# A change to a kernel

A Trainium2 kernel in raw Bass. Each change is traced through the code before it is run; then its result is given, and at the end why.

## The inputs

From the reference program:

~~~python
D_MODEL = 1024
BATCH = 1
SEQ = 512
DEPTH = 2
PLE_DIM = 256
HEAD_DIM = 64
CHUNK = 128
A_HEADS = 4
A_WIDTH = A_HEADS * HEAD_DIM
B_HEADS = 6
B_WIDTH = B_HEADS * HEAD_DIM
RET_THETA = 10000.0
C_HEADS = 6
C_KV_HEADS = 2
C_GROUP = C_HEADS // C_KV_HEADS
C_WIDTH = C_HEADS * HEAD_DIM
C_KV_WIDTH = C_KV_HEADS * HEAD_DIM
WINDOW = 128
ROPE_THETA = 500000.0
ROPE_DIM = HEAD_DIM // 4
MIX_WIDTH = A_WIDTH + B_WIDTH + C_WIDTH
IN_SIZES = (A_WIDTH, A_WIDTH, B_WIDTH, B_WIDTH, B_WIDTH, B_WIDTH, C_WIDTH, C_KV_WIDTH, C_KV_WIDTH)
IN_WIDTH = 2 * A_WIDTH + 4 * B_WIDTH + C_WIDTH + 2 * C_KV_WIDTH
D_FF = ((8 * D_MODEL + 3 * 256 - 1) // (3 * 256)) * 256
EPS = 1e-6
NEG_INF = -1e30
kernel_name = 'hymba_style_gmlp_retention_swa_hybrid'
_drawn_inputs = setup_inputs
def setup_inputs(seed: int = 0) -> dict:
    key = jax.random.key(seed)
    ks = jax.random.split(key, 19)
    f32 = jnp.float32
    def nrm(k, shape, scale):
        return jax.random.normal(k, shape, f32) * scale
    def gain(k, shape):
        return 1.0 + 0.1 * jax.random.normal(k, shape, f32)
    return {
        'x': nrm(ks[0], (BATCH, SEQ, D_MODEL), 1.0),
        'p': nrm(ks[1], (DEPTH, BATCH, SEQ, PLE_DIM), 1.0),
        'norm_mix_pre': gain(ks[2], (DEPTH, D_MODEL)),
        'w_in': nrm(ks[3], (DEPTH, D_MODEL, IN_WIDTH), D_MODEL ** -0.5),
        'gmlp_ln_w': gain(ks[4], (DEPTH, A_WIDTH)),
        'gmlp_ln_b': nrm(ks[5], (DEPTH, A_WIDTH), 0.02),
        'gmlp_ws': nrm(ks[6], (DEPTH, A_HEADS, CHUNK, CHUNK), CHUNK ** -0.5),
        'gmlp_bs': 1.0 + nrm(ks[7], (DEPTH, A_HEADS, CHUNK), 0.1),
        'ret_gn_w': gain(ks[8], (DEPTH, B_WIDTH)),
        'attn_sinks': nrm(ks[9], (DEPTH, C_HEADS), 0.5),
        'w_out': nrm(ks[10], (DEPTH, MIX_WIDTH, D_MODEL), MIX_WIDTH ** -0.5),
        'norm_mix_post': gain(ks[11], (DEPTH, D_MODEL)),
        'norm_ffn_pre': gain(ks[12], (DEPTH, D_MODEL)),
        'w_ffn_in': nrm(ks[13], (DEPTH, D_MODEL, 2 * D_FF), D_MODEL ** -0.5),
        'w_ffn_out': nrm(ks[14], (DEPTH, D_FF, D_MODEL), D_FF ** -0.5),
        'norm_ffn_post': gain(ks[15], (DEPTH, D_MODEL)),
        'w_ple_gate': nrm(ks[16], (DEPTH, D_MODEL, D_MODEL), D_MODEL ** -0.5),
        'w_ple_proj': nrm(ks[17], (DEPTH, PLE_DIM, D_MODEL), PLE_DIM ** -0.5),
        'ple_norm': gain(ks[18], (DEPTH, D_MODEL)),
    }
def setup_inputs(seed=0):
    import zlib
    import numpy as np
    out = dict(_drawn_inputs(seed))
    spreads = {}
    factors = {'gmlp_ln_b': 6.022, 'attn_sinks': 3.251}
    for name, (base, spread) in spreads.items():
        noise = np.random.default_rng([zlib.crc32(name.encode()), seed]).standard_normal(out[name].shape)
        drawn = base * np.exp(spread * noise) if base else spread * noise
        out[name] = jnp.asarray(drawn.astype(out[name].dtype))
    for name, factor in factors.items():
        out[name] = (out[name] * factor).astype(out[name].dtype)
    return out
~~~

## The kernel

This version passes the check below. Parts that the changes do not touch are left out, as marked.

~~~python
import numpy as np
import concourse.bass as bass
from concourse import mybir
F32 = mybir.dt.float32
F32R = mybir.dt.float32r
BF16 = mybir.dt.bfloat16
I32 = mybir.dt.int32
ALU = mybir.AluOpType
ACT = mybir.ActivationFunctionType
AX = mybir.AxisListType
P = 128
D = 1024
S = 512
TILES = S // P
KD = D // P
HD = 64
A_HEADS = 4
B_HEADS = 6
C_HEADS = 6
C_KV = 2
BW = B_HEADS * HD
# ... lines 22 to 32 left out
GROUPS = {
    "ckv": (2 * AW + 5 * BW, 256),
    "qa": (2 * AW + 3 * BW, 2 * P),
    "qb": (2 * AW + 3 * BW + 2 * P, 2 * P),
    "qc": (2 * AW + 3 * BW + 4 * P, 2 * P),
    "bk": (2 * AW, BW),
    "bv": (2 * AW + BW, BW),
    "a": (0, 2 * AW),
    "bg": (2 * AW + 2 * BW, BW),
# ... lines 42 to 62 left out
    layer, s = divmod(g, NS)
    return (layer * (NS - NF + 1) + (s if s < FO0 else s - NF + 1)) % SLOTS
def plan_products():
    order = []
    for j in FAST:
        order += [(1, j), (5, j), (6, j)]
        order += [(7, j - 1)] if j > PLAIN else []
        order += [(3, j), (2, j)]
        order += [(4, j - 1)] if j > PLAIN else []
    return order + [(7, LAST), (4, LAST)]
PRODUCTS = plan_products()
OPERANDS = ["A11", "A12", "S1", "S3", "A22", "S2", "S4"]
LEFT = {1: "A11", 2: "A12", 3: "S4", 4: "A22", 5: "S1", 6: "S2", 7: "S3"}
RIGHT = {1: (0, 0), 2: (1, 0), 3: (1, 1)}
GATE = [1, 5, 6, 3, 7, 2, 4]
GLEFT = {1: "A11", 2: "A12", 3: "S4", 4: "A22", 5: "S1", 6: "S2", 7: "S3"}
GRIGHT = {1: "B11", 2: "B21", 3: "B22", 4: "T4", 5: "T1", 6: "T2", 7: "T3"}
USED_BY = {left: p for p, left in LEFT.items()}
COMBOS = ["S1", "S2", "S4", "S3"]
LOWS = ["A11", "S1", "S2", "S4"]
def plan_mixers():
    at = {}
    def put(u, *e):
        at.setdefault(u, []).append(e)
    for i in range(2 * len(TURNED)):
        put((6, 8, 10, 12, 16, 17)[i], "q_rope", i)
    put(8, "swa_T")
    for c in range(TILES):
        u = (13, 18, 23, 28)[c]
        put(u, "swa_cur", c)
        put(u + 1, "swa_prev", c)
        if c:
            put(u + 1, "swa_o", c - 1)
            put(u + 1, "swa_yhi", c - 1)
        put(u + 1, "swa_exp", c)
        if c:
            put(u + 1, "swa_ylo", c - 1)
        put(u + (2, 1, 2, 2)[c], "swa_norm", c)
        put(u + (5, 4, 4, 5)[c], "swa_mask", c)
        put(u + 5, "swa_PT", c)
    for name in ("swa_o", "swa_yhi", "swa_ylo"):
        put(35, name, TILES - 1)
    for c in range(TILES):
# ... lines 106 to 122 stand in the diff
    strips = {kind: [s for s in STRIPS if s[0] == kind] for kind, _, _ in STRIPS}
    ins, o, f, fo = (strips[kind] for kind in ("in", "out", "ffn", "fo"))
    ple = ("ple", None, 0)
    layer = 0
    def add(*e, lay=None):
        ev.append((layer if lay is None else lay, e))
    def mm(strip, m, lay=None):
        add("mm", strip, m, lay=lay)
    def close(strip):
        add("conv", SIDX[strip] + SLOTS)
    def tail(pair, renew, after):
        for m in range(TILES):
            mm(pair[0], m)
            if m >= 1:
                add(*renew, m - 1)
            if m >= 2:
                add("T", after, m - 2)
                if m == TILES - 1 and after == "ffn":
                    add("hraw", 0)
                    close(pair[0])
            if m >= 1 and after == "ffn":
                add("pre", after, m - 1)
            mm(pair[1], m)
            if after == "gate" and m == 1:
                add("ghi", "T1")
                add("glo", "T1")
    for e in (("T", "mix", 0), ("conv", 0), ("mm", ins[0], 0), ("T", "mix", 1), ("pre", "mix", 0), ("T", "mix", 2),
              ("evac", ins[0], 0), ("pre", "mix", 1), ("mm", ins[0], 1), ("T", "mix", 3), ("conv", 1), ("pre", "mix", 2),
              ("evac", ins[0], 1), ("mm", ins[0], 2), ("pre", "mix", 3), ("mm", ins[0], 3), ("evac", ins[0], 2),
              ("conv", 2), ("mm", ins[1], 0), ("evac", ins[0], 3), ("mm", ins[1], 1)):
        add(*e)
    close(ins[0])
    for layer in range(depth):
        at = plan_mixers()
        u = 4
        late = None
        for s in ins[1:]:
            for m in range(TILES):
                if u >= 6:
                    mm(s, m)
                for e in at.pop(u, ()):
                    add(*e)
# ... lines 165 to 182 left out
        add("ret_yT", TILES - 1)
# ... lines 184 to 372 left out
def build_trunk(nc, depth, x_in, p_t, pre_mix, w_in, ln_w, ln_b, ws_t, bs_t, gn_w, sinks, w_out,
                post_mix, pre_ffn, w_ffn_in, w_ffn_out, post_ffn, w_gate, w_ple, ple_norm,
                table, later, turns, out):
    KB = 1024
    BASE = (nc.sbuf_base + 31) // 32 * 32
    def place(name, shape, dt, kb):
        return nc.alloc_sbuf_tensor_at(name, shape, dt, offset=BASE + int(kb * KB))
    x = place("x", [P, TILES, D], F32, 0)
    h_hi = place("h_hi", [P, KD, S], F32R, 16)
    h_lo = place("h_lo", [P, KD, S], F32R, 32)
    T_hi = place("T_hi", [P, 4, 4, S // 2], F32R, 48)
    T_lo = place("T_lo", [P, 4, 4, S // 2], F32R, 64)
    mid_T = place("mid_T", [P, FCH - 12, S], F32R, 48)
    mid = place("mid", [P, FCH, S], F32, 80)
    mid_lo = place("mid_lo", [P, FCH, S], F32R, 80)
    T_sum = place("T_sum", [P, 4, 4, S // 2], F32, 64)
    ext_sum = place("ext_sum", [P, 3 * 512], F32, 130)
    h_raw = place("h_raw", [P, 2, 4, S // 2], F32, 116)
    ext_hi = place("ext_hi", [P, 3 * 512], F32R, 124)
    ext_lo = place("ext_lo", [P, 3 * 512], F32R, 130)
    w_sum = [place(f"w_sum{i}", [P, 2 * PIECE], F32, 172 + 8 * i) for i in range(SLOTS)]
    five = [place(f"five{i}", [P, 256], F32, 196 + i) for i in range(2)]
    silu_u = place("silu_u", [P, 256], F32, 198)
    one = place("one", [P, 256], F32, 199)
    two = place("two", [P, 256], F32, 220)
    raw = [place(f"raw{i}", [P, PIECE], F32, (136, 140, 144, 212, 216)[i]) for i in range(RAWS)]
    w_hi = [place(f"w_hi{i}", [P, 2 * PIECE], F32R, 148 + 8 * i) for i in range(SLOTS)]
    w_lo = [place(f"w_lo{i}", [P, 2 * PIECE], F32R, 172 + 8 * i) for i in range(SLOTS)]
    post_w = place("post_w", [P, D], F32, 196)
    mix_col = place("mix_col", [P, KD], F32, 204.21875)
    tab = place("tab", [P, TABLE_W], F32, 200)
    later_m = place("later_m", [P, P], I32, 204.75)
    tiny = place("tiny", [P, 216], F32, 203.34375)
    decay = place("decay", [P, TILES, 4, B_HEADS], F32, 204.25)
    gn_col = place("gn_col", [P, 3], F32, 204.625)
    lnw = place("lnw", [P, AW], F32, 205.75)
    lnb = place("lnb", [P, AW], F32, 206.75)
    silu_g = place("silu_g", [P, S], F32, 205.75)
    y_hi = place("y_hi", [P, KD, S], F32R, 48)
    still = place("still", [P, 512], BF16, 48)
    y_lo = place("y_lo", [P, KD, S], F32R, 64)
    bg = place("bg", [P, TILES, BW], F32, 80)
# ... lines 415 to 421 stand in the diff
    ptu = [place(f"ptu{i}", [P, C_HEADS, P], F32, (116, 54)[i]) for i in range(2)]
    q_raw = [place(f"q_raw{i}", [P, S], F32, 86 + 2 * i) for i in range(2)]
    q_turn = [place(f"q_turn{i}", [P, S], F32, (90, 69)[i]) for i in range(2)]
    cos_q = [place(f"cos_q{i}", [P, S], F32, (80, 84)[i]) for i in range(2)]
    sin_q = [place(f"sin_q{i}", [P, S], F32, (82, 67)[i]) for i in range(2)]
    ck = place("ck", [P, TILES, P], F32, 116)
    rope_a = place("rope_a", [P, BW], F32, 120.5)
    rope_b = place("rope_b", [P, BW], F32, 122)
    ret_oc = [place(f"ret_oc{c}", [P, BW], F32, (119, 116, 117.5, 50.5)[c]) for c in range(TILES)]
    ret_y = bk
    late_a = place("late_a", [P, BW], F32, 110)
    late_b = place("late_b", [P, BW], F32, 111.5)
    ret_sq = place("ret_sq", [P, BW], F32, 120.5)
    cT = place("cT", [P, 4, S], F32, 123.5)
    uv = place("uv", [P, TILES, 2 * AW], F32, 123.5)
    cv = place("cv", [P, TILES, 2, HD], F32, 207.75)
    dv = place("dv", [P, 2, 2, HD], F32, 210)
    wsT = place("wsT", [P, A_HEADS, P], F32, 134)
    vn = place("vn", [P, TILES, AW], F32, 110)
    vsq = place("vsq", [P, AW], F32, 115)
    state = place("state", [P, 3, P], F32, 196)
    upds = {"mix": place("upd", [P, D], F32, 92), "ffn": place("upd_f", [P, D], F32, 128)}
    xn = [place(f"xn{i}", [P, D], F32, 96 + 4 * i) for i in range(2)]
    junk = place("junk", [P, D], BF16, 104)
    junk_f = place("junk_f", [P, D], BF16, 132)
    pre_w = place("pre_w", [P, D], F32, 106)
    ple_n = place("ple_n", [P, TILES, D], F32, 64)
    gw = place("gw", [P, KD, 2, 512], F32, 80)
    gw_lo = place("gw_lo", [P, KD, 2, 512], F32R, 80)
    t1_sum = place("t1_sum", [P, 4, 512], F32, 48)
    t1_lo = place("t1_lo", [P, 4, 512], F32R, 48)
    t2_sum = [place(f"t2_sum{i}", [P, 2, 512], F32, (56, 112)[i]) for i in range(2)]
    b11_hi = place("b11_hi", [P, 4, 512], F32R, 136)
    t1_hi = place("t1_hi", [P, 4, 512], F32R, 212)
    raw_a, low_a = (place(f"{n}_a", [P, 6, 2, 4, P], t, 124)[:, 0:6:5] for n, t in (("raw", F32), ("low", F32R)))
    raw_b, low_b = (place(f"{n}_b", [P, 2, 2, 4, P], t, 116) for n, t in (("raw", F32), ("low", F32R)))
    kept = {5: place("kept5", [P, 2, 512], F32, 132),
            6: place("kept6", [P, 2, 512], F32, 60)}
    sig = {3: place("sig3", [P, 2, 512], F32, 196), 2: place("sig2", [P, 2, 512], F32, 124)}
    sig[7], sig[4] = kept[5], sig[3]
    b21_hi = place("b21_hi", [P, 4, 512], F32R, 48)
    junk_m = place("junk_m", [P, D], BF16, 56)
# ... lines 464 to 504 left out
    banks = [nc.alloc_psum_tensor(f"bank{i}", [P, 512], F32) for i in range(8)]
# ... lines 506 to 566 left out
    ret_T = sem("ret_T")
    ret_kT = sem("ret_kT")
    ret_sc = sem("ret_sc")
# ... lines 570 to 572 left out
    ret_state = sem("ret_state")
    ret_oread = sem("ret_oread")
# ... lines 575 to 579 left out
    y_lo_ready = sem("y_lo_ready")
    ws_ready = sem("ws_ready")
    gm_v = sem("gm_v")
# ... lines 583 to 630 left out
    dve_step = sem("dve_step")
# ... lines 632 to 636 left out
    for layer, e in schedule:
        if e[0] in ("swa_o", "ret_yT", "gmlp_yT"):
            order_yT += [(layer, e)] * (2 if e[0] == "gmlp_yT" else 1)
    def y_count(layer, e):
        return len(order_yT) - order_yT[::-1].index((layer, e))
    order_T = [(layer, *e[1:]) for layer, e in schedule if e[0] == "T"]
    def t_count(layer, stage, m, half=1):
        return 2 * order_T.index((layer, stage, m)) + half + 1
    order_h = [(*t, half) for t in order_T for half in range(2) if t[1] != "gate" or t[2] < 2 or half]
    def h_count(layer, stage, m, half=1):
# ... lines 647 to 655 left out
    def g_count(layer, p, t=1):
# ... lines 657 to 704 left out
        layer, stage, m = order_post[n - 1]
# ... lines 706 to 729 left out
    def operand(layer, name, j, n=512):
# ... lines 731 to 748 left out
        return mid_T[:, k - 12, :].rearrange("p (h t) -> p h t", h=2)
    def mid_free(layer, k):
        if k < 4:
            return mm_done, used_count(layer * NS + F0 + PLAIN - 1)
        return st_mm, st_count(layer, 2, LAST) if k < 12 else st_count(layer, 4, LAST)
    def group_final(gname):
        n = 1 if GROUPS[gname][1] == 256 else 2
        return ("in", gname, n - 1)
    def evac(layer, gname, m):
        return evac_act, layer * 4 * len(ACT_EVAC) + 4 * ACT_EVAC.index(gname) + m + 1
    def pieces(g):
        layer, (kind, name, i) = g // NS, STRIPS[g % NS]
        def view(w, k0, kn, c0, cn):
            return w[layer, k0 * P:(k0 + kn) * P, c0:c0 + cn].rearrange("(k p) c -> p k c", p=P)
        if kind == "in":
            c0, width = GROUPS[name]
            kn = KD // (1 if width == 256 else 2)
            return [view(w_in, i * kn + j * kn // 2, kn // 2, c0, width) for j in range(2)]
        if kind == "ffn":
            return [view(w_ffn_in, 0, KD, j * FF + i * P, P) for j in range(2)]
        w = {"out": w_out, "fo": w_ffn_out, "ple": w_ple}[kind]
        return [view(w, 2 * i + j, 1, 0, D) for j in range(2)]
    def piece_size(g):
        kind, name, _ = STRIPS[g % NS]
        return GROUPS[name][1] * (4 if GROUPS[name][1] == 256 else 2) if kind == "in" else PIECE
    QUARTERS = [slice(q * D // 4, (q + 1) * D // 4) for q in range(4)]
    def ends(layer, m):
        return layer == depth - 1 and m == TILES - 1
    def halves_of(layer, p, t):
        if p == 4 and t and layer == depth - 1:
            return slice(0, 256), slice(256, 512)
        return (slice(0, 512),)
    def in_parts(g, j):
        kind, name, i = STRIPS[g % NS]
        n = piece_size(g)
        if kind == "out" and 2 <= 2 * i + j < 5:
            return [(slice(0, n), gn_col[:, 2 * i + j - 2:2 * i + j - 1])]
        if kind != "in":
            return [(slice(0, n), None)]
        width = GROUPS[name][1]
        kn = n // width
        k0 = (i * 2 + j) * kn
        return [(slice(k * width, (k + 1) * width), mix_col[:, k0 + k:k0 + k + 1]) for k in range(kn)]
# ... lines 792 to 800 stand in the diff
            def load_x(m):
                sp.dma_start(x[:, m, :], x_in[m * P:(m + 1) * P, :]).then_inc(x_loaded[m], 16)
            sp.dma_start(tab[:, 0:P], table[:, 0:P]).then_inc(ident_loaded, 16)
            sp.dma_start(x[:, 0, 0:512], x_in[0:P, 0:512]).then_inc(x_first, 16)
            sp.dma_start(x[:, 0, 512:D], x_in[0:P, 512:D]).then_inc(x_loaded[0], 16)
            for g in range(depth * NS):
                layer, s = divmod(g, NS)
                if s == 0 and layer:
                    sp.wait_ge(g_mm, g_count(layer - 1, 3))
                if s == 3:
                    if layer:
                        sp.wait_ge(g_half, layer)
                        sp.wait_ge(g_late, layer)
                        sp.wait_ge(x_new, x_count(layer - 1, "ffn", 3))
                    sp.dma_start(wsT[:], ws_t[layer]).then_inc(ws_loaded, 16)
                    sp.dma_start(bs, bs_t[layer]).then_inc(params_loaded, 16)
                    sp.dma_start(snk, sinks[layer:layer + 1, :].partition_broadcast(P)).then_inc(params_loaded, 16)
                    sp.dma_start(gn_col[:], gn_w[layer]).then_inc(params_loaded, 16)
                    sp.dma_start(lnw[:], ln_w[layer:layer + 1, :].partition_broadcast(P)).then_inc(params_loaded, 16)
                    sp.dma_start(lnb[:], ln_b[layer:layer + 1, :].partition_broadcast(P)).then_inc(params_loaded, 16)
                if 3 <= s < 5:
                    i = s - 3
                    if layer:
                        sp.wait_ge(g_mm, g_count(layer - 1, 4))
                        sp.wait_ge(x_new, x_count(layer - 1, "gate", 3))
                    sp.dma_start(cos_q[i][:], turns[2 * i]).then_inc(turns_loaded[i], 16)
                    sp.dma_start(sin_q[i][:], turns[2 * i + 1]).then_inc(turns_loaded[i], 16)
                if s == SIDX[("ffn", None, 0)]:
                    sp.wait_ge(ret_o, (layer + 1) * TILES)
                    sp.dma_start(post_w[:], post_mix[layer:layer + 1, :].partition_broadcast(P)).then_inc(post_w_loaded, 16)
                    sp.dma_start(pre_w[:], pre_ffn[layer:layer + 1, :].partition_broadcast(P)).then_inc(pre_w_loaded, 16)
                if s == SIDX[("fo", None, 3)]:
                    sp.wait_ge(st_mid2, nth(layer, LAST))
                    sp.dma_start(post_w[:], post_ffn[layer:layer + 1, :].partition_broadcast(P)).then_inc(post_w_loaded, 16)
                if s == SIDX[("ple", None, 0)]:
                    sp.wait_ge(mm_done, used_count(layer * NS + SIDX[("fo", None, 5)]))
                    if layer + 1 < depth:
                        sp.dma_start(mix_col[:], pre_mix[layer + 1]).then_inc(mix_col_loaded, 16)
                    sp.dma_start(p_raw[:], p_t[layer].rearrange("(k p) t -> p k t", p=P)).then_inc(p_loaded, 16)
                if 6 <= s < 6 + len(TURNED):
                    for i in (2 * s - 12, 2 * s - 11):
                        b = i % 2
                        half = HD // 8 if i < 3 else HD // 2
# ... lines 844 to 890 left out
        def _(pe):
# ... lines 892 to 1051 left out
            def block_of(layer, strip, m):
# ... lines 1053 to 1061 left out
                elif kind == "out":
                    if i == 3:
                        if m < 2:
                            pe.wait_ge(*evac(layer, GNAMES[-1], 2 * m + 1))
                        if m == 2:
                            pe.wait_ge(y_lo_ready, y_count(layer, ("ret_yT", 3)))
                    need = {2: ("ret_yT", m), 3: ("swa_o", m), 1: ("ret_yT", m), 0: ("gmlp_yT",)}[i]
                    if m == 3:
                        need = ("gmlp_yT",)
                    pe.wait_ge(y_lo_ready, y_count(layer, need))
# ... lines 1072 to 1114 left out
            def rows(g):
                return slice(HD * g, HD * (g + 1))
# ... lines 1117 to 1122 left out
            for layer, e in schedule:
# ... lines 1124 to 1147 left out
                    last.then_inc(swa_T, 1)
                elif kind in ("swa_cur", "swa_prev"):
                    c = e[1]
                    k0 = c if kind == "swa_cur" else c - 1
                    if k0 < 0:
                        continue
                    if kind == "swa_cur":
                        pe.wait_ge(swa_cT, layer + 1)
                        pe.wait_ge(q_roped, 6 * layer + 3)
                        if c >= 2:
                            pe.wait_ge(y_lo_ready, y_count(layer, ("swa_o", c - 2)))
                    else:
                        pe.wait_ge(swa_S, layer * TILES + c + 1)
                    for j in range(3):
                        for g in range(2):
                            last = pe.matmul(swa_bank(c, g)[:, j * P:(j + 1) * P],
                                             cT[rows(g), j, ts(c)], cT[rows(g), 3, ts(k0)],
                                             start=True, stop=True, skip_group_check=True)
                    last.then_inc(swa_cur if kind == "swa_cur" else swa_prev, 1)
                elif kind == "swa_PT":
                    c = e[1]
                    pe.wait_ge(swa_pn, layer * TILES + c + 1)
                    for hh in range(C_HEADS):
                        last = pe.transpose(swa_bank(c, hh // 3)[:, (hh % 3) * P:(hh % 3 + 1) * P],
                                            prob[c % 2][:, hh, :], T_("ident"))
                    last.then_inc(swa_PT, 1)
                elif kind == "swa_o":
                    c = e[1]
                    pe.wait_ge(swa_PTm, layer * TILES + c + 1)
                    if c:
                        pe.wait_ge(pt_copied0, layer * (TILES - 1) + c)
                        pe.wait_ge(dv_ready, layer * (TILES - 1) + c)
                    pairs = ([(ptu[c % 2], cv[:, c - 1, :, :]), (ptl[c % 2], dv[:, c % 2, :, :])] if c
                             else [(ptl[0], cv[:, 0, :, :])])
                    for i, (probs, values) in enumerate(pairs):
                        for g in range(2):
                            last = pe.matmul(swa_bank(c, 1)[rows(g), 0:BW], values[:, g, :],
                                             probs[:, 3 * g:3 * g + 3, :], start=(i == 0),
                                             stop=(i == len(pairs) - 1), skip_group_check=True)
                    last.then_inc(y_T, 1)
                elif kind == "ret_T":
                    c = e[1]
# ... lines 1190 to 1212 stand in the diff
                elif kind == "ret_o":
# ... lines 1214 to 1219 stand in the diff
                        if c:
                            pe.matmul(banks[4][:, j * P:(j + 1) * P], qT[:, j, ts(c)], state[:, j, :],
                                      start=True, stop=False, skip_group_check=True)
                        for g in range(2):
                            cols = slice(j * P + g * HD, j * P + (g + 1) * HD)
                            last = pe.matmul(banks[4][:, cols], scm[:, g, j, :], bv[:, c, cols],
                                             start=(c == 0), stop=True, skip_group_check=True)
                    last.then_inc(ret_o, 1)
                    if c < TILES - 1:
                        for j in range(3):
                            last = pe.matmul(banks[5][:, j * P:(j + 1) * P], bk[:, c, j * P:(j + 1) * P],
                                             bv[:, c, j * P:(j + 1) * P], start=True, stop=True,
                                             skip_group_check=True)
                        last.then_inc(ret_kv, 1)
                elif kind == "ret_yT":
                    c = e[1]
# ... lines 1236 to 1243 stand in the diff
                    last.then_inc(y_T, 1)
                elif kind == "gmlp_mix":
                    pe.wait_ge(gm_vn, layer * TILES + TILES)
                    pe.wait_ge(ws_ready, layer + 1)
                    pe.wait_ge(y_lo_ready, y_count(layer, ("ret_yT", 2)))
                    for hh in range(A_HEADS):
                        col = (hh % 2) * TILES * HD
                        last = pe.matmul(banks[6 + hh // 2][:, col:col + TILES * HD], wsT[:, hh, :],
                                         vn[:, :, hh * HD:(hh + 1) * HD], start=True, stop=True,
                                         skip_group_check=True)
                    last.then_inc(gm_mix, 1)
                elif kind == "gmlp_yT":
                    pe.wait_ge(gm_ya, layer + 1)
                    for k in range(2):
                        for c in range(TILES):
                            last = pe.transpose(banks[6 + k][:, c * P:(c + 1) * P],
                                                uv[:, c, k * P:(k + 1) * P], T_("ident"))
                        last.then_inc(y_T, 1)
        @block.scalar
        def _(act):
            act.dma_start(mix_col[:], pre_mix[0]).then_inc(mix_col_loaded, 16)
            view = list(pieces(0))[0]
            first = raw[0][:, 0:piece_size(0)].rearrange("p (k c) -> p k c", k=view.shape[1])
            act.dma_start(first[:, 0:2, :], view[:, 0:2, :]).then_inc(first_raw[0], 16)
            act.dma_start(first[:, 2:4, :], view[:, 2:4, :]).then_inc(raw_loaded[0], 16)
            def y_split(layer, e, bank, dst):
                n = y_count(layer, e)
                act.wait_ge(y_T, n)
                act.activation(dst, bank, ACT.Copy).then_inc(y_hi_ready, 1)
            def conv(g, both=(0, 1)):
                if g >= depth * NS:
                    return
                n = piece_size(g)
                layer, s = divmod(g, NS)
                if FO0 <= s < FO0 + 3:
                    act.wait_ge(st_mm, (st_count(layer, 7, LAST - 1), st_count(layer, 4, LAST - 1),
                                        st_count(layer, 7, LAST))[s - FO0])
                elif layer and s < SLOTS:
                    act.wait_ge(g_mm, g_count(layer - 1, (3, 2, 4)[s]))
                elif g >= SLOTS:
                    act.wait_ge(mm_done, used_count(g - SLOTS))
                for j in both:
# ... lines 1286 to 1377 left out
            for layer, e in schedule:
# ... lines 1379 to 1522 left out
                                src = banks[7][:, :]
                            act.activation(sig[p][:, t, cols], src[:, cols], ACT.Sigmoid).then_inc(g_sig, 1)
                elif kind == "mid":
                    j = e[1]
                    act.wait_ge(mm_done, mm_count(layer, ("ffn", None, j), 1))
                    if j or layer:
                        act.wait_ge(prod_ready, layer * PLAIN + j)
                    if j == 0:
                        act.wait_ge(gm_vn, (layer + 1) * TILES)
                    act.activation(silu_g[:], banks[2 * (j % 4)][:, :], ACT.Silu).then_inc(silu_ready, 1)
                elif kind == "swa_T":
                    act.wait_ge(swa_T, layer + 1)
                    act.activation(cT[:, 3, :], banks[6][:, :], ACT.Copy).then_inc(swa_cT, 1)
                elif kind == "swa_cur":
                    c = e[1]
                    act.wait_ge(swa_cur, layer * TILES + c + 1)
                    if c >= 2:
                        act.wait_ge(swa_PT, layer * TILES + c - 1)
                    for g in range(2):
                        last = act.activation(prob[c % 2][:, 3 * g:3 * g + 3, :],
                                              swa_bank(c, g)[:, 0:BW].rearrange("p (h t) -> p h t", h=3),
                                              ACT.Copy)
                    last.then_inc(swa_S, 1)
                elif kind == "swa_exp":
                    c = e[1]
                    act.wait_ge(swa_m, layer * TILES + c + 1)
                    act.wait_ge(q_scaled, layer * TILES + c + 1)
                    for hh in range(C_HEADS):
                        act.activation(prob[c % 2][:, hh, :], prob[c % 2][:, hh, :], ACT.Exp, scale=s_q[c],
                                       bias=negm[c % 2][:, hh:hh + 1], accum_out=psum_k[c % 2][:, hh:hh + 1])
                    act.activation(esink[c % 2], dsink[c % 2], ACT.Exp).then_inc(swa_exp, 1)
                elif kind == "swa_PT" and e[1]:
                    c = e[1]
                    act.wait_ge(swa_PT, layer * TILES + c + 1)
                    act.activation(ptu[c % 2][:, 3:6, :], swa_bank(c, 1)[:, 0:BW].rearrange("p (h t) -> p h t", h=3),
                                   ACT.Copy).then_inc(pt_copied1, 1)
                    act.wait_ge(pt_masked0, layer * TILES + c + 1)
                    act.activation(ptu[c % 2][:, 0:3, :], swa_bank(c, 0)[:, 0:BW].rearrange("p (h t) -> p h t", h=3),
                                   ACT.Copy).then_inc(pt_copied0, 1)
                elif kind == "swa_yhi":
                    c = e[1]
                    y_split(layer, ("swa_o", c), swa_bank(c, 1)[:, 0:BW].rearrange("p (k t) -> p k t", k=3),
                            y_hi[:, 5:8, c * P:(c + 1) * P])
# ... lines 1566 to 1572 stand in the diff
                    act.wait_ge(ret_o, layer * TILES + c + 1)
                    act.activation(ret_oc[c][:], banks[4][:, 0:BW], ACT.Copy)
                    if c or layer:
                        act.wait_ge(ret_v, layer * TILES + c)
                    act.activation(ret_sq[:], banks[4][:, 0:BW], ACT.Square).then_inc(ret_oread, 1)
                elif kind == "ret_yT":
                    c = e[1]
                    y_split(layer, e, ret_y_bank(c)[:, 0:BW].rearrange("p (k t) -> p k t", k=3),
                            y_hi[:, 2:5, c * P:(c + 1) * P])
                elif kind == "gmlp_yT":
                    n = y_count(layer, e)
                    for k in range(2):
                        act.wait_ge(y_T, n - 1 + k)
                        act.activation(y_hi[:, k, :], banks[6 + k][:, :], ACT.Copy).then_inc(y_hi_ready, 1)
                elif kind in ("mm", "evac") and e[1][0] == "in":
                    _, strip, m = e
                    name = strip[1]
                    if (kind == "evac") != (layer == 0 and name == "ckv"):
                        continue
                    if name in TURNED and m % 2:
                        i = 2 * TURNED.index(name) + m // 2
                        n = 6 * layer + i + 1
                        b = i % 2
                        act.wait_ge(mm_done, mm_count(layer, strip, m))
                        if n > 2:
                            act.wait_ge(q_roped, n - 2)
                        if i < 2:
                            act.wait_ge(q_zeroed, 2 * layer + i + 1)
                        act.activation(q_raw[b][:], banks[i % 4][:, :], ACT.Copy).then_inc(q_evac, 1)
                    if strip != group_final(name) or name not in ACT_EVAC:
                        continue
                    act.wait_ge(mm_done, mm_count(layer, strip, m))
                    if name == "ckv":
                        act.wait_ge(pre_r, pre_count(layer, "mix", m))
                        act.activation(ck[:, m, :], banks[m][:, 0:P], ACT.Copy, scale=r_mix[m])
                        act.activation(cv[:, m, :, 0:HD], banks[m][:, P:2 * P].rearrange("p (g d) -> p g d", g=2),
                                       ACT.Copy, scale=r_mix[m]).then_inc(evac_act, 1)
                    elif name == "bk":
                        act.activation(bk[:, m, :], banks[m][:, 0:BW], ACT.Copy).then_inc(evac_act, 1)
                    elif name == "bv":
                        if m == 0:
                            act.wait_ge(q_roped, 6 * layer + 6)
                        act.activation(bv[:, m, :], banks[m][:, 0:BW], ACT.Copy).then_inc(evac_act, 1)
                    elif name == "bg":
                        act.activation(bg[:, m, :], banks[m][:, 0:BW], ACT.Silu, scale=r_mix[m]).then_inc(evac_act, 1)
# ... lines 1618 to 1623 left out
        def _(pool):
# ... lines 1625 to 1657 left out
            for layer, e in schedule:
# ... lines 1659 to 1700 left out
                elif kind == "swa_cur":
                    c = e[1]
                    pool.wait_ge(evac_act, evac(layer, "ckv", c)[1])
                    if c > 2:
                        pool.wait_ge(y_T, y_count(layer, ("swa_o", c - 2)))
# ... lines 1706 to 1727 left out
        def _(dve):
# ... lines 1729 to 1786 left out
            def y_split(layer, e, bank, hi, lo):
                dve.wait_ge(y_hi_ready, y_count(layer, e))
                done(dve.tensor_tensor(lo, bank, hi.bitcast(F32), ALU.subtract), y_lo_ready)
# ... lines 1790 to 1900 left out
            for layer, e in schedule:
# ... lines 1902 to 2089 left out
                elif kind == "swa_prev":
                    c = e[1]
                    dve.wait_ge(swa_S, layer * TILES + c + 1)
                    if c == 0:
                        dve.wait_ge(params_loaded, 16 * 5 * (layer + 1))
                        dve.wait_ge(consts_loaded, 16)
                        landed(spent.get("nsnk"))
                        spent["nsnk"] = done(dve.tensor_scalar(nsnk, snk, -1.0, None, ALU.mult), dve_step)
                    else:
                        dve.wait_ge(swa_prev, layer * 3 + c)
                    o = c % 2
                    for g in range(2):
                        old = (swa_bank(c, g)[:, 0:BW].rearrange("p (h t) -> p h t", h=3) if c
                               else neg_big[:, :, None].to_broadcast([P, 3, P]))
                        last = dve.copy_predicated(prob[o][:, 3 * g:3 * g + 3, :], mask3(later_m[:]), old)
                    step(last)
                    dve.wait_ge(q_scaled, layer * TILES + c + 1)
                    step(dve.tensor_reduce(mx[o], prob[o][:], AX.X, ALU.max))
                    step(dve.scalar_tensor_tensor(out=negm[o], in0=mx[o], scalar=s_qn[c], in1=nsnk,
                                                  op0=ALU.mult, op1=ALU.min))
                    done(dve.tensor_tensor(dsink[o], snk, negm[o], ALU.add), swa_m)
                elif kind == "swa_norm":
                    c = e[1]
                    o = c % 2
                    dve.wait_ge(swa_exp, layer * TILES + c + 1)
                    step(dve.tensor_tensor(rl[o], psum_k[o], esink[o], ALU.add))
                    step(dve.reciprocal(rl[o], rl[o]))
                    done(dve.tensor_tensor(prob[o][:], prob[o][:], rl[o][:, :, None].to_broadcast([P, 6, P]),
                                           ALU.mult), swa_pn)
                elif kind == "swa_mask":
                    c = e[1]
                    dve.wait_ge(swa_PT, layer * TILES + c + 1)
                    for g in range(2):
                        if g and c:
                            dve.wait_ge(pt_copied1, layer * (TILES - 1) + c)
                        b3 = swa_bank(c, g)[:, 0:BW].rearrange("p (h t) -> p h t", h=3)
                        done(dve.tensor_tensor(ptl[c % 2][:, 3 * g:3 * g + 3, :], b3, mask3(T_("lowT")), ALU.mult),
                             (pt_masked0, swa_PTm)[g])
                elif kind == "swa_ylo":
                    c = e[1]
                    y_split(layer, ("swa_o", c), swa_bank(c, 1)[:, 0:BW].rearrange("p (k t) -> p k t", k=3),
                            y_hi[:, 5:8, c * P:(c + 1) * P], y_lo[:, 5:8, c * P:(c + 1) * P])
                elif kind == "ret_sc":
                    c = e[1]
# ... lines 2134 to 2140 stand in the diff
                    c = e[1]
                    if c < TILES - 1:
                        dve.wait_ge(ret_kv, layer * 3 + c + 1)
                        if c == 0:
                            dve.wait_ge(state_zero, layer + 1)
                        landed(spent.get("state"))
                        for r in (slice(0, HD), slice(HD, P)):
                            st = state[r, :, r]
                            kv = banks[5][:, 0:BW].rearrange("p (j e) -> p j e", j=3)[r, :, r]
                            last = dve.tensor_tensor(st, st, kv, ALU.add)
                        spent["state"] = done(last, ret_state)
                    dve.wait_ge(ret_oread, layer * TILES + c + 1)
                    done(dve.tensor_reduce(rvar[c], heads(ret_sq[:], 6), AX.X, ALU.add), ret_v)
                elif kind == "ret_norm":
                    c = e[1]
                    dve.wait_ge(evac_act, evac(layer, "bg", c)[1])
                    dve.wait_ge(ret_r, layer * TILES + c + 1)
                    done(dve.tensor_tensor(ret_y[:, c, :], ret_oc[c][:], bg[:, c, :], ALU.mult), ret_yr)
                elif kind == "ret_yT":
                    c = e[1]
                    y_split(layer, e, ret_y_bank(c)[:, 0:BW].rearrange("p (k t) -> p k t", k=3),
                            y_hi[:, 2:5, c * P:(c + 1) * P], y_lo[:, 2:5, c * P:(c + 1) * P])
                elif kind == "gmlp_v":
                    m = e[1]
                    dve.wait_ge(evac_act, evac(layer, "a", m)[1])
                    v = heads(uv[:, m, AW:2 * AW], A_HEADS)
                    step(dve.tensor_reduce(gmu, v, AX.X, ALU.add))
                    step(dve.tensor_scalar(gmu, gmu, 1.0 / HD, None, ALU.mult))
                    step(dve.tensor_tensor(heads(vn[:, m, :], A_HEADS), v,
                                           gmu[:, :, None].to_broadcast([P, A_HEADS, HD]), ALU.subtract))
                    step(dve.tensor_tensor(vsq[:], vn[:, m, :], vn[:, m, :], ALU.mult))
                    if m > 1 or layer:
                        dve.wait_ge(gm_r, layer * TILES + m - 1)
                    done(dve.tensor_reduce(gvar[m % 2], heads(vsq[:], A_HEADS), AX.X, ALU.add), gm_v)
                elif kind == "gmlp_mix":
                    dve.wait_ge(gm_mix, layer + 1)
                    for b in range(2):
                        mixed = banks[6 + b][:, :].rearrange("p (h c d) -> p h c d", h=2, c=TILES)
                        bias = bs[:, 2 * b:2 * b + 2, None, None].to_broadcast([P, 2, TILES, HD])
                        both = vn[:, :, 2 * b * HD:(2 * b + 2) * HD].rearrange("p c (h d) -> p h c d", h=2)
                        biased = done(dve.tensor_tensor(both, mixed, bias, ALU.add), dve_step)
                    landed(biased)
                    u = uv[:, :, 0:AW]
                    done(dve.tensor_tensor(u, u, vn[:], ALU.mult), gm_ya)
                elif kind == "gmlp_yT":
                    n = y_count(layer, e)
                    for k in range(2):
                        dve.wait_ge(y_hi_ready, n - 1 + k)
                        done(dve.tensor_tensor(y_lo[:, k, :], banks[6 + k][:, :], y_hi[:, k, :].bitcast(F32),
                                          ALU.subtract), y_lo_ready)
# ... lines 2191 to 2204 left out
def turned_last(w):
    a, bq, bk, bv, bg, cq, ckv = np.split(w, np.cumsum([2 * AW] + 5 * [BW]), 2)
    cq = cq.reshape(*w.shape[:2], C_KV, C_HEADS // C_KV, HD).transpose(0, 1, 3, 2, 4).reshape(cq.shape)
    return np.concatenate([a, bk, bv, bg, cq, bq, ckv], 2)
def heads_in_pairs(w):
    low = AW + BW
# ... lines 2211 to 2244 left out
~~~

## The check

Each version is built for the chip and then run in the instruction-level simulator with its race detector on. The run must end, and the outputs must be finite and agree with the reference within bounds. A version can fail by a data race, a semaphore race, a deadlock, NaN or inf, wrong values, a read of memory that it has not written, or a refusal by the build. The simulator fills memory that was never written with NaN and refuses most reads of bytes that still belong to an earlier tile.

## Change 1, to the kernel above

~~~diff
--- before.py
+++ after.py
@@ -106,17 +106,21 @@
         u = (31, 35, 39, 43)[c]
         if c < 2:
             put((29, 35)[c], "ret_T", c)
-        put(u + 2, "ret_sc", c)
+        if c < 2:
+            put(u + 2, "ret_sc", c)
+        if c == 1:
+            put(u + 2, "ret_T", 2)
+            put(u + 2, "ret_T", 3)
         put(u + 3, "ret_o", c)
         if 1 <= c < TILES - 1:
-            put(u + 3, "ret_T", c + 1)
+            put(u + 3, "ret_sc", c + 1)
         put(37 + c if c < 3 else 41, "gmlp_v", c)
         put(38 + c if c < 3 else 42, "gmlp_n", c)
         put((23, 34, 34, 35)[c], "k_rope", c)
     for c in range(TILES):
         put(44 + c if c < TILES - 1 else 48, "ret_norm", c)
         if c < TILES - 1:
-            put(46 + c, "ret_yT", c)
+            put((46, 48, 48)[c], "ret_yT", c)
     return at
 def plan_schedule(depth):
     ev = []
@@ -415,7 +419,7 @@
     bv = place("bv", [P, TILES, BW], F32, 86)
     bk = place("bk", [P, TILES, BW], F32, 92)
     qT = place("qT", [P, 3, S], F32, 98)
-    kT = place("kT", [P, 3, P], F32, 104)
+    kT = [place(f"kT{i}", [P, 3, P], F32, (104, 113, 114.5)[i]) for i in range(3)]
     scm = place("scm", [P, 2, 3, P], F32, 107)
     prob = [place(f"prob{i}", [P, C_HEADS, P], F32, (110, 48)[i]) for i in range(2)]
     ptl = [place(f"ptl{i}", [P, C_HEADS, P], F32, (113, 64)[i]) for i in range(2)]
@@ -792,9 +796,11 @@
     def swa_bank(c, g):
         return banks[4 + 2 * (c % 2) + g]
     def ret_T_bank(c):
-        return 4 if c < 2 else 6
+        return 4 if c < 2 else 4 + c
+    def ret_sc_bank(c, g):
+        return banks[(4 if c < 2 else 6) + g]
     def ret_y_bank(c):
-        return banks[7] if c < TILES - 1 else banks[5]
+        return banks[(7, 6, 7, 5)[c]]
     with nc.Block() as block:
         @block.sync
         def _(sp):
@@ -1190,23 +1196,25 @@
                     pe.wait_ge(b_roped, layer * TILES + c + 1)
                     if c == 1:
                         pe.wait_ge(ret_oread, layer * TILES + 1)
+                    elif c == 3:
+                        pe.wait_ge(y_lo_ready, y_count(layer, ("swa_o", 3)))
                     for j in range(3):
                         last = pe.transpose(banks[ret_T_bank(c)][:, j * P:(j + 1) * P], bk[:, c, j * P:(j + 1) * P],
                                             T_("ident"))
                     last.then_inc(ret_T, 1)
                 elif kind == "ret_sc":
                     c = e[1]
-                    pe.wait_ge(ret_kT, layer * TILES + c + 1)
-                    if c:
-                        pe.wait_ge(ret_oread, layer * TILES + c)
-                        pe.wait_ge(ret_state, layer * 3 + c)
-                    else:
+                    pe.wait_ge(ret_kT, layer * TILES + (c + 1 if c < 2 else TILES))
+                    if c == 1:
+                        pe.wait_ge(ret_oread, layer * TILES + 1)
+                        pe.wait_ge(ret_state, layer * 3 + 1)
+                    elif c == 0:
                         pe.wait_ge(y_lo_ready, y_count(layer, ("swa_o", 2)))
                     if c == 0:
                         pe.wait_ge(q_roped, 6 * layer + 6)
                     for j in range(3):
                         for g in range(2):
-                            last = pe.matmul(banks[4 + g][:, j * P:(j + 1) * P], kT[rows(g), j, :],
+                            last = pe.matmul(ret_sc_bank(c, g)[:, j * P:(j + 1) * P], kT[max(c - 1, 0)][rows(g), j, :],
                                              qT[rows(g), j, ts(c)], start=True, stop=True,
                                              skip_group_check=True)
                     last.then_inc(ret_sc, 1)
@@ -1214,6 +1222,8 @@
                     c = e[1]
                     pe.wait_ge(ret_scm, layer * TILES + c + 1)
                     pe.wait_ge(v_ready, layer * TILES + c + 1)
+                    if c >= 2:
+                        pe.wait_ge(ret_oread, layer * TILES + c)
                     if c:
                         pe.wait_ge(ret_state, layer * 3 + c)
                     for j in range(3):
@@ -1236,8 +1246,8 @@
                     pe.wait_ge(ret_yr, layer * TILES + c + 1)
                     if c == 0:
                         pe.wait_ge(y_lo_ready, y_count(layer, ("swa_o", 3)))
-                    elif c < TILES - 1:
-                        pe.wait_ge(y_lo_ready, y_count(layer, ("ret_yT", c - 1)))
+                    elif c == 2:
+                        pe.wait_ge(y_lo_ready, y_count(layer, ("ret_yT", 0)))
                     for k in range(3):
                         last = pe.transpose(ret_y_bank(c)[:, k * P:(k + 1) * P], ret_y[:, c, k * P:(k + 1) * P],
                                             T_("ident"))
@@ -1566,7 +1576,7 @@
                 elif kind == "ret_T":
                     c = e[1]
                     act.wait_ge(ret_T, layer * TILES + c + 1)
-                    act.activation(kT[:], banks[ret_T_bank(c)][:, 0:BW].rearrange("p (k t) -> p k t", k=3),
+                    act.activation(kT[max(c - 1, 0)][:], banks[ret_T_bank(c)][:, 0:BW].rearrange("p (k t) -> p k t", k=3),
                                    ACT.Copy).then_inc(ret_kT, 1)
                 elif kind == "ret_o":
                     c = e[1]
@@ -2134,7 +2144,7 @@
                     dve.wait_ge(ret_sc, layer * TILES + c + 1)
                     for g in range(2):
                         last = dve.tensor_tensor(scm[:, g, :, :],
-                                                 banks[4 + g][:, 0:BW].rearrange("p (h t) -> p h t", h=3),
+                                                 ret_sc_bank(c, g)[:, 0:BW].rearrange("p (h t) -> p h t", h=3),
                                                  mask3(T_("lowT")), ALU.mult)
                     done(last, ret_scm)
                 elif kind == "ret_o":
~~~

### Trace

1. The diff, in order.
   - `plan_mixers`: `ret_sc` stays at u+2 for c=0 and 1. `ret_T` 2 and 3 move to u=37. `ret_sc` 2 and 3 go to 38 and 42. `ret_yT` goes to 46, 48, 48.
   - `kT` becomes three buffers of [P,3,128] F32 at 104, 113 and 114.5 KiB.
   - `ret_T_bank` is now 4, 4, 6, 7. `ret_sc_bank` is 4/5 for c<2 and 6/7 after. `ret_y_bank` is 7, 6, 7, 5.
   - PE `ret_T` gains a wait on `y_lo_ready` at c=3.
   - PE `ret_sc` has new waits on `ret_kT`. Those on `ret_oread` and `ret_state` stay only for c=1. Bank and `kT` index change.
   - PE `ret_o` gains a `ret_oread` wait for c>=2.
   - PE `ret_yT` drops its wait at c=1, and c=2 waits on `ret_yT` 0.
   - ACT `ret_T` writes `kT[max(c-1,0)]`; DVE `ret_sc` reads `ret_sc_bank`.

2. Event order by hand. `u = (31, 35, 39, 43)[c]`.
   - u=37: c=0 first puts `gmlp_v` 0; c=1 then puts `ret_sc` 1, `ret_T` 2, `ret_T` 3.
   - u=38: `gmlp_n` 0, `ret_o` 1, `ret_sc` 2, `gmlp_v` 1.
   - u=39: `gmlp_v` 2 among others. u=41: `gmlp_v` 3.
   - u=42: `ret_o` 2, `ret_sc` 3, `gmlp_n` 3.
   - u=46: `ret_o` 3, `ret_yT` 0, `ret_norm` 2. u=48: `ret_yT` 1, `ret_yT` 2, `ret_norm` 3.

3. Does `ret_T` 2 or 3 overwrite a live bank? Bank 6 last held `swa_PT` 3, group 0. `swa_o` 3 (u=35) waits `pt_copied0`, and the ACT copy behind that waits `pt_masked0`, so both readers are done before PE goes on. Bank 7 held the `swa_o` 3 output, read by ACT and then DVE. The added wait `y_count(layer, ("swa_o", 3))` covers both, since DVE waits `y_hi_ready` first. Both banks are free.

4. Is `ret_sc` 2 into banks 6/7 safe? It waits `ret_kT` = 4 in layer 0, so ACT has read both banks. For `ret_sc` 3 in the same banks, PE `ret_o` 2 stands before it and waits `ret_scm` = 3, which DVE posts after reading both. Closed.

5. The lost `ret_oread`/`ret_state` waits for c>=2: scores no longer touch banks 4/5. `ret_o` 2 writes bank 4 and waits `ret_oread` = 2, ACT's second read. Its kv product into bank 5 follows `ret_state` = 2. Closed. The single `scm`: DVE for c=2 waits `ret_sc` 2, issued after `ret_o` 1 on PE. The Trainium skill's TensorE page states that matmuls start and complete in program order, so `ret_o` 1 has finished reading `scm`.

6. Deadlock? PE meets `ret_T` 3 at u=37. It needs `b_roped` = 4 from `k_rope` 3, scheduled at 35, and `swa_ylo` 3, also at 35. `ret_sc` 2 needs four `ret_kT` increments, all from ACT `ret_T` events at or before 37. No cycle shows. The `k_rope` body is among the left out lines.

7. `ret_yT` banks. `ret_yT` 0 takes bank 7 and 1 takes bank 6; both last held `ret_sc` 3, read before `ret_scm` = 4, which `ret_o` 3 awaited on PE. `ret_yT` 2 in bank 7 waits the DVE split of 0. `gmlp_mix` waits `ret_yT` 2, and the DVE splits of 1 and 2 run in order. `ret_yT` 3 takes bank 5, whose last kv was consumed before `ret_o` 3. All close.

8. SBUF bytes of the new buffers. Each is 3*128*4 = 1536 B = 1.5 KiB. `kT[1]` covers 113 to 114.5 and `kT[2]` covers 114.5 to 116.
   - `ptl[0]`, 3 KiB at 113, covers both. Its last use is swa c=2, read by PE `swa_o` 2 at u=29, before `ret_T` 2 and 3. Closed.
   - `vn` = [P,4,AW] at 110. `AW` is the reference's 256 (and `lnw` at 205.75 and `lnb` at 206.75 are 1 KiB apart), so `vn` covers 110 to 114, with `vn[:, 3, :]` at 113 to 114.
   - `vsq` = [P,AW] at 115 covers 115 to 116.

9. `kT[1]` against `vn[:, 3, :]`: `gmlp_v` 3 writes it on DVE at u=41. DVE handled `ret_sc` 2 at u=38 and waited there on PE's `ret_sc`, which follows PE's reads of `kT[1]`. The overwrite comes after the last read. Closed.

10. `kT[2]` against `vsq`: the upper 1 KiB of `kT[2]` (115 to 116) is all of `vsq`. The writer is ACT at `ret_T` 3: `act.wait_ge(ret_T, layer * TILES + c + 1)`, that is 4, then a write of `kT[2]`. DVE `gmlp_v` m does `step(dve.tensor_tensor(vsq[:], ...))` and then reduces `vsq`, for m=0 at 37 and m=1 to 3 at 38, 39 and 41.

11. Is ACT's write ordered with `gmlp_v` 0? ACT's wait is met by PE's `ret_T` 3. PE's waits behind it include `b_roped`, `swa_o` 3's `y_lo_ready`, and in `ret_sc` 1 `ret_kT` = 2, `ret_oread` = 1 and `ret_state` = 1. On DVE the last two trace back to `ret_o` 0 at u=34; none is posted by `gmlp_v` 0, which signals `gm_v`. `gmlp_n` 0 comes at 38, after `ret_T` 3. In layer 0, DVE's `gmlp_v` 0 itself waits, of other engines' work, only on `evac(layer, "a", 0)`, ACT work from u=36. So DVE's write and read of `vsq` and ACT's write of `kT[2]` have nothing printed between them.

12. Does the later side close? `gmlp_v` 1 follows DVE `ret_sc` 2, which follows `ret_kT` = 4, so its `vsq` write comes after ACT's write of `kT[2]`. But PE reads `kT[2]` in `ret_sc` 3 at u=42, after `gmlp_v` 1, 2 and 3 in the schedule. That PE event waits only `ret_kT` = 4, already met, and `ret_o` 2 before it waits `ret_scm`, `v_ready`, `ret_oread` and `ret_state`; the `ret_scm` and `ret_state` increments come from DVE events before `gmlp_v` 1, and `ret_oread` from ACT `ret_o` 1. DVE does not wait for `ret_sc` 3 before writing `vsq`. So PE's read and DVE's three writes are unordered as well; when DVE runs first, a third of the keys is replaced by squares of `vn` (bytes 512 to 1536 of the row, more than half).

13. The last phrase of step 12 is corrected: 1024 of 1536 bytes are replaced, which is two thirds of the row, head pairs j=1 and 2 whole.

14. Weighing. Banks, semaphores and order close. `kT[2]` on `vsq` is met in layer 0 already, first as ACT's write against `gmlp_v` 0, then as PE's read against `gmlp_v` 1 to 3. With the race detector on, unordered access to the same SBUF bytes is the likely first report; wrong scores for chunk 3 are the consequence behind it. The forecast is a data race.

Verdict before the run: it fails with a data race (chance of passing: 4 in 100).

### Result

The version failed with a data race.

~~~text
RaceCondition: Single-core race (core 0)
WRITE(kT2_100) without proper synchronization with prior op READ(vsq_132) which is DVE instruction #182, but this WRITE is only synchronized with DVE instructions through #173.
Prior Instruction I-13055 : DVE TensorReduce wait:S[dve_step]>=39 out=[dt.float32@tiny_85_set+163:[[216, 128], [1, 4]]] in=[dt.float32@vsq_132_set:[[256, 128], [64, 4], [1, 64]]] op=AluOpType.add axis=AxisListType.X  update:S[gm_v]++1
Current Instruction I-9828 : ACT Activation wait:S[ret_T]>=4 out=[dt.float32@kT2_100_set:[[384, 128], [1, 384]]] in=[dt.float32@bank7_set:[[512, 128], [1, 384]], 0, 1, 0] func=ActivationFunctionType.Copy  update:S[ret_kT]++1
~~~

## Trying a fix

Step 11 found it: `kT2_100` is `kT[2]`, written by ACT I-9828 on `ret_T` 4, and `vsq_132` is read by DVE #182, `gmlp_v` 0's reduction. Step 12's PE read has the same cure: `kT[0]`, idle after `ret_sc` 1, can hold chunk 3.

~~~diff
--- before.py
+++ after.py
@@ -420,5 +420,5 @@
     bk = place("bk", [P, TILES, BW], F32, 92)
     qT = place("qT", [P, 3, S], F32, 98)
-    kT = [place(f"kT{i}", [P, 3, P], F32, (104, 113, 114.5)[i]) for i in range(3)]
+    kT = [place(f"kT{i}", [P, 3, P], F32, (104, 113)[i]) for i in range(2)]
     scm = place("scm", [P, 2, 3, P], F32, 107)
     prob = [place(f"prob{i}", [P, C_HEADS, P], F32, (110, 48)[i]) for i in range(2)]
@@ -1215,5 +1215,5 @@
                     for j in range(3):
                         for g in range(2):
-                            last = pe.matmul(ret_sc_bank(c, g)[:, j * P:(j + 1) * P], kT[max(c - 1, 0)][rows(g), j, :],
+                            last = pe.matmul(ret_sc_bank(c, g)[:, j * P:(j + 1) * P], kT[int(c == 2)][rows(g), j, :],
                                              qT[rows(g), j, ts(c)], start=True, stop=True,
                                              skip_group_check=True)
@@ -1577,5 +1577,5 @@
                     c = e[1]
                     act.wait_ge(ret_T, layer * TILES + c + 1)
-                    act.activation(kT[max(c - 1, 0)][:], banks[ret_T_bank(c)][:, 0:BW].rearrange("p (k t) -> p k t", k=3),
+                    act.activation(kT[int(c == 2)][:], banks[ret_T_bank(c)][:, 0:BW].rearrange("p (k t) -> p k t", k=3),
                                    ACT.Copy).then_inc(ret_kT, 1)
                 elif kind == "ret_o":
~~~

Nothing of `kT` remains on `vsq`. PE issues `ret_sc` 1 before `ret_T` 3, so ACT's wait for `ret_T` 4 also covers the last read of the old `kT[0]`; `ret_sc` 3 still waits for all four `ret_kT` counts. The bytes at 104 KiB served every chunk before the change, to a later slot. `kT[1]` stays clear of `vn` by step 9. The remaining risk is a hidden bank or left-out-line fault, which seems small. Chance of passing: 85 in 100.

The patched version passed the check.

The pass confirms that chunk 3's keys can share `kT[0]`. The run did not test any of the three hunks alone, and the patched version was not run on a chip. The patch cures the fault: `kT` no longer meets `vsq`, and no wait is added. It gives up the third buffer, yet `ret_T` 2 and 3 stay at u=37. Moving `vsq` to bytes that nothing else uses in these steps would remove this overlap too; that was not run. "`kT[1]` stays clear of `vn`" is false in bytes: 113 to 114 is shared, ordered by step 9.

## Why change 1 failed

The rule is that two engines' uses of the same SBUF bytes, at least one of them a write, need an order between them, and a new buffer's range has to be added up from its offset and shape. In the kernel before the change, `kT` stood at 104 and never met `vsq`, so these lines needed no such order.

A chip could give wrong values: the Trainium skill's page "Trainium Architecture — The Big Picture" calls unsynchronized concurrent access to the same memory a real hazard. ACT's write could replace squares before the reduce.

The trace in hindsight. Steps 10 and 11 decided it: the overlap, and the missing order between ACT's write and `gmlp_v` 0.

Step 11 is false in "On DVE the last two trace back to `ret_o` 0": `ret_oread` is posted by ACT's `Square`; only `ret_state` comes from DVE. Step 12 is false in "a third of the keys is replaced": bytes 512 to 1536 are 1024 of 1536, two thirds, as step 13 corrects.

Step 6's `k_rope` and step 12's PE waits between u=38 and 42 rest on left-out lines. Step 12's second pair, PE's read against later `vsq` writes, was not reported. The patched version lacks it, since `kT` and `vsq` no longer overlap.

To carry over. When a change adds buffers at hand-chosen SBUF offsets, add up each one's byte range against every buffer live in the same steps, and for each overlap look for an order, made by waits together with each engine's own order, that puts every write of one buffer after the other buffer's earlier reads and writes. Check it both ways: the new buffer's write after the old one's last use, and the old buffer's next write after the new one's last read.
